# A change to a kernel

A Trainium2 kernel in raw Bass. Each change is traced through the code before it is run; then its result is given, and at the end why.

## The inputs

From the reference program:

~~~python
D_MODEL = 1024
BATCH = 1
SEQ = 2048
DEPTH = 1
HEAD_DIM = 64
N_Q_HEADS = 8
N_KV_HEADS = 2
GQA_GROUP = N_Q_HEADS // N_KV_HEADS
ATTN_WIDTH = N_Q_HEADS * HEAD_DIM
KV_WIDTH = N_KV_HEADS * HEAD_DIM
WINDOW = 128
BLOCK = 128
POOL_WIDTH = D_MODEL - ATTN_WIDTH
POOL_SIZES = (2, 4, 8, 16)
N_POOL_GROUPS = len(POOL_SIZES)
POOL_GROUP_DIM = POOL_WIDTH // N_POOL_GROUPS
IN_WIDTH = ATTN_WIDTH + 2 * KV_WIDTH + POOL_WIDTH
MIX_WIDTH = ATTN_WIDTH + POOL_WIDTH
N_BUCKETS = 32
MAX_DISTANCE = 128
D_FF = -(-8 * D_MODEL // (3 * 256)) * 256
PLE_DIM = 256
EPS = 1e-6
kernel_name = "hymba_swa_sink_pool_hybrid"
_drawn_inputs = setup_inputs
def setup_inputs(seed: int = 0) -> dict:
    key = jax.random.key(seed)
    ks = jax.random.split(key, 20)
    f32 = jnp.float32
    nrm = lambda k, shape, s: jax.random.normal(k, shape, f32) * s
    return {
        "x": nrm(ks[0], (BATCH, SEQ, D_MODEL), 1.0),
        "p": nrm(ks[1], (DEPTH, BATCH, SEQ, PLE_DIM), 1.0),
        "w_in": nrm(ks[2], (DEPTH, D_MODEL, IN_WIDTH), D_MODEL ** -0.5),
        "w_out": nrm(ks[3], (DEPTH, MIX_WIDTH, D_MODEL), MIX_WIDTH ** -0.5),
        "g_attn_norm": 1.0 + nrm(ks[4], (DEPTH, D_MODEL), 0.05),
        "g_q": 1.0 + nrm(ks[5], (DEPTH, HEAD_DIM), 0.05),
        "g_k": 1.0 + nrm(ks[6], (DEPTH, HEAD_DIM), 0.05),
        "attn_sinks": nrm(ks[7], (DEPTH, N_Q_HEADS), 1.0),
        "rel_bias": nrm(ks[8], (N_BUCKETS, N_Q_HEADS), 0.3),
        "w_pool": nrm(ks[9], (DEPTH, N_POOL_GROUPS, POOL_GROUP_DIM, POOL_GROUP_DIM), POOL_GROUP_DIM ** -0.5),
        "pool_scale": 1.0 + nrm(ks[10], (DEPTH, POOL_WIDTH), 0.1),
        "g_ffn_norm": 1.0 + nrm(ks[11], (DEPTH, D_MODEL), 0.05),
        "w_gate": nrm(ks[12], (DEPTH, D_MODEL, D_FF), D_MODEL ** -0.5),
        "w_up": nrm(ks[13], (DEPTH, D_MODEL, D_FF), D_MODEL ** -0.5),
        "w_down": nrm(ks[14], (DEPTH, D_FF, D_MODEL), D_FF ** -0.5),
        "g_ple_norm": 1.0 + nrm(ks[15], (DEPTH, D_MODEL), 0.05),
        "w_ple_gate": nrm(ks[16], (DEPTH, D_MODEL, D_MODEL), D_MODEL ** -0.5),
        "w_ple_proj": nrm(ks[17], (DEPTH, PLE_DIM, D_MODEL), PLE_DIM ** -0.5),
    }
def setup_inputs(seed=0):
    import zlib
    import numpy as np
    out = dict(_drawn_inputs(seed))
    spreads = {}
    factors = {'g_q': 8.0, 'g_k': 8.0, 'attn_sinks': 200.0, 'g_ple_norm': 7.747, 'rel_bias': 3.402}
    for name, (base, spread) in spreads.items():
        noise = np.random.default_rng([zlib.crc32(name.encode()), seed]).standard_normal(out[name].shape)
        drawn = base * np.exp(spread * noise) if base else spread * noise
        out[name] = __import__('jax').numpy.asarray(drawn.astype(out[name].dtype))
    for name, factor in factors.items():
        out[name] = (out[name] * factor).astype(out[name].dtype)
    return out
~~~

## The kernel

This version passes the check below. Parts that the changes do not touch are left out, as marked.

~~~python
import numpy as np
from contextlib import ExitStack
import concourse.bass as bass
from concourse import mybir
F32 = mybir.dt.float32
F32R = mybir.dt.float32r
BF16 = mybir.dt.bfloat16
ALU = mybir.AluOpType
ACT = mybir.ActivationFunctionType
AX = mybir.AxisListType
P = 128
HEAD_DIM = 64
NQ = 8
NKV = 2
PAIRS = NQ // NKV
QW = NQ * HEAD_DIM
# ... lines 17 to 19 left out
POOL_SIZES = (2, 4, 8, 16)
NPOOL = len(POOL_SIZES)
# ... lines 22 to 29 left out
T = 512
NB = T // P
# ... lines 32 to 37 left out
Z_AT = {0: 0, 1: 10, 2: 28, 3: 46}
# ... lines 39 to 73 left out
STEPS = 4 * NB + LAG_PV
SUMS_AT = {3: ((0, 0),), 5: ((1, 0), (1, 1)), 7: ((2, 0),), 8: ((2, 1), (2, 2)), 10: ((3, 0), (3, 1)),
# ... lines 76 to 84 stand in the diff
NORMS = 12
Z_ORDER = (2, 3, 4, 5, 0, 1, 6, 7, 8, 9)
# ... lines 87 to 89 left out
def build(nc, x, p, w_in, w_out, g_attn, g_q, g_k, sinks, rel_bias, w_pool, pool_scale, g_ffn,
          w_gate, w_up, w_down, g_ple, w_ple_gate, w_ple_proj, identity, onehot, edge, out):
    NT, KC = x.shape[0], x.shape[2]
    D = KC * P
    KP = w_ple_proj.shape[0] // P
    band_d = nc.dram_tensor("band", (NQ, BAND), F32, kind="Internal")
    scratch = nc.dram_tensor("band_rows", (NQ, BAND_COPIES * BAND), F32, kind="Internal")
# ... lines 97 to 102 stand in the diff
        sbase = (nc.sbuf_base + 63) // 64 * 64
        def sb(name, shape, kb, dt=F32):
            return nc.alloc_sbuf_tensor_at(name, list(shape), dt, offset=sbase + int(kb * KB))
        def sem(name):
            return ctx.enter_context(nc.semaphore(name))
# ... lines 108 to 125 left out
        probsT_hi = sb("probsT_hi", [P, 4, 2, P], 83.4375, F32R)
        probsT_lo = sb("probsT_lo", [P, 4, 2, P], 87.4375, F32R)
# ... lines 128 to 133 stand in the diff
        h_last = sb("h_last", [P, KC, T], ROWS2)
        qkv0 = sb("qkv0", [P, NB, QKW + KVW], ROWS2)
# ... lines 136 to 139 left out
        w_parts = [sb(f"w_parts{i}", [P, 2, PANEL], at, F32R) for i, at in enumerate((WRAW, WHI, WLO))]
        stage = sb("stage", [P, 4, T], STAGE)
        wp_raw = sb("wp_raw", [P, NPOOL, P], HNT)
# ... lines 143 to 193 left out
        def sb_small(name, shape):
            at = small[0]
# ... lines 196 to 200 left out
        scale_sb = sb_small("scale_sb", [P, NPOOL])
# ... lines 202 to 215 left out
        bank = [ctx.enter_context(nc.psum_tensor(f"bank{i}", [P, T], F32)) for i in range(8)]
        ident_landed, gain_landed, consts = sem("ident_landed"), sem("gains_landed"), sem("consts_landed")
# ... lines 218 to 222 left out
        wp_hi_done, wp_lo_done = sem("wp_hi_done"), sem("wp_lo_done")
        landed = [sem("panel_landed_even"), sem("panel_landed_odd")]
        hi_done, lo_done, panel_used = sem("panel_hi"), sem("panel_lo"), sem("panel_used")
# ... lines 226 to 230 left out
        nhi, nlo, features_half_read = sem("norm_hi"), sem("norm_lo"), sem("first_chunks_read")
# ... lines 232 to 234 left out
        zkv, zq, kvcopied, qcopied, ucopied = (
# ... lines 236 to 241 left out
        logits, scaled, exped, sink_back, rden_done, pnorm = (
            sem("logits"), sem("scaled"), sem("exped"), sem("sinks_put_back"), sem("rden_done"),
            sem("probs_normalised"))
        q_hi_done, k_hi_done, probsT_hi_done = (
            sem("q_T_hi"), sem("k_T_hi"), sem("probs_T_hi"))
# ... lines 247 to 255 stand in the diff
            [sem(f"a_landed{i}") for i in range(4)], sem("a12_again_landed"), sem("a_sums"),
            sem("a_hi"), sem("a_lo"))
# ... lines 258 to 280 left out
        CONSTS = 8 * 16
# ... lines 282 to 298 left out
        def q_used(t):
            return Z_AT[t] + 4
        def kv_used(t):
            return Z_AT[t] + 6
        def qkv_of(s):
            return (qkv0, qkv1)[s % 2]
        def mix_of(s):
# ... lines 306 to 313 stand in the diff
            return bank[6][head_rows(rows), 2 * P * j:2 * P * (j + 1)].rearrange("p (c q) -> p c q", c=2)
        def logits_at(j, c):
            return bank[4 if j == 0 else 7][:, c % 2 * 2 * P:(c % 2 + 1) * 2 * P]
        def h_of(t):
            return h_last if t == NT - 1 else h
# ... lines 319 to 369 left out
        def rows(w, k0, k1, cols):
            v = w.rearrange("(k h p) n -> h p k n", h=2, p=64)
            return [v[part, :, k0:k1, cols] for part in range(2)]
# ... lines 373 to 383 left out
        def _(sp):
            def store_parts(i):
                sp.wait_ge(lo_done, i + 1)
                for part, src in enumerate((panel_hi(i), panel_lo(i))):
                    sp.dma_start(w_split[i - KEPT_FROM, part], src.bitcast(F32)
                                 ).then_inc(parts_stored[i % 2], 16)
            def load_z(t, c):
                if t < 2:
                    load(Z_AT[t] + c, z_panel(t, c))
                elif t == 2 and c == 0:
                    store_parts(SPLIT_END - 2)
# ... lines 395 to 400 stand in the diff
                    sp.wait_ge(sums4, FPAIRS * ((i - ROW_PANELS) // (2 * PLE_P) + 1))
# ... lines 402 to 405 left out
                for dst, src in panel_parts(i, halves):
                    sp.dma_start(dst, src).then_inc(landed[i % 2], 16)
            def z_panel(t, at):
                c = z_panels(t)[at]
                if c < 2:
                    return rows(w_in, 4 * c, 4 * c + 4, slice(QW, QW + 2 * KVW))
                if c < 6:
                    return rows(w_in, 2 * c - 4, 2 * c - 2, slice(0, QW))
                c0 = QW + 2 * KVW + (c - 6) * P
                return rows(w_in, 0, KC, slice(c0, c0 + P))
            def out_panel(c):
                e, r = c // 4, OUT_ORDER[c % 4]
                cols = slice(e * T, (e + 1) * T)
# ... lines 419 to 425 stand in the diff
                e, r = (j - 2) // 4, (j - 2) % 4
                return rows(w_ple_gate, 2 * r, 2 * r + 2, slice(e * T, (e + 1) * T))
# ... lines 428 to 430 left out
            def load_bias():
                sp.wait_ge(band_stored, 32)
                for at in range(0, P, BAND_COPIES):
                    for j in range(2):
                        sp.dma_start(bias[at:at + BAND_COPIES, :, j, :], table(j, at)).then_inc(bias_landed, 16)
# ... lines 436 to 460 left out
            def load_a(half, which):
                if which == 0:
                    sp.wait_ge(n2_stored[0], 64 * (half + 1))
                    sp.wait_ge(n2_stored[1], 64 * (half + 1))
                    if half:
                        sp.wait_ge(panel_used, ple_at(1))
# ... lines 467 to 470 left out
                    dst, src = a21, a_block(half, 1, 0)
                elif which == 1:
                    sp.wait_ge(panel_used, ple_at(1) if half else Z_AT[3] + 18)
                    dst, src = a_raw[0], a_block(half, 0, 0)
                elif which == 2:
# ... lines 476 to 482 stand in the diff
                    sp.wait_ge(panel_used, ple_at(1) if half else Z_AT[3] + 18)
                    dst, src = a_raw[1], a_block(half, 0, 1)
                sp.dma_start(dst[:, :, :], src).then_inc(a_landed[which], 16)
            def load_a12_again(half):
                sp.wait_ge(panel_used, ple_at(1) + PLE_P if half else ROW_PANELS)
# ... lines 488 to 490 left out
            def load_pair(half, c, blocks=(0, 1, 3, 2)):
# ... lines 492 to 496 left out
                elif c == 0:
                    sp.wait_ge(panel_used, ple_at(1) + 2)
# ... lines 499 to 518 left out
            def down_rows(ff, k, e):
                at = (FPAIRS * ff + k) * P
# ... lines 521 to 685 left out
        def _(pool):
# ... lines 687 to 735 left out
            def sum_level(s, g, n):
# ... lines 737 to 739 left out
                lo = 2 * step - 1
# ... lines 741 to 751 left out
            def pool_rest(s, g):
                pool.wait_ge(pool_hi, 4 * s + g + 1)
                nc.gpsimd.tensor_tensor(mix_of(s)[1][:, 4 + g, :], sum_a[:, CARRY:],
                                        mix_of(s)[0][:, 4 + g, :].bitcast(F32),
                                        ALU.subtract).then_inc(pool_lo, 1)
                pool.wait_ge(pooled, 4 * s + g + 1)
                nc.gpsimd.tensor_copy(u[:, g, 0:CARRY], u[:, g, T:T + CARRY]).then_inc(u_carried, 1)
# ... lines 759 to 775 left out
            def z_section(t):
                for half in range(20):
# ... lines 778 to 781 left out
                    if t == 0 and half < 8:
                        for j in {0: (1,), 2: (2, 3), 4: (4, 5), 6: (6, 7)}.get(half, ()):
# ... lines 784 to 788 left out
                        spread_band()
                    if t == 0 and 8 <= half < 15:
# ... lines 791 to 796 stand in the diff
                                add_squares(NORM2[t - 2], k, sq, acc)
                        if half == SUM2_AT + 1:
                            powers(NORM2[t - 2])
                    if half in QK_SQUARES_AT.get(t, {}):
                        squares_qk(t, QK_SQUARES_AT[t][half])
                    if half in QK_POWERS_AT.get(t, {}):
# ... lines 803 to 839 left out
            def late_half(half):
# ... lines 841 to 843 left out
                    powers(NORM3[g])
                for g in (2 * half, 2 * half + 1):
# ... lines 846 to 851 stand in the diff
            def spread_band():
                pool.wait_ge(band_stored, 16)
# ... lines 854 to 872 left out
            pool.wait_ge(out_stored, 128 * NT - 64)
            pool.wait_ge(last_stored, 16 * (NB + 1))
        @block.scalar
        def _(act):
            act.dma_start(gains[:, 0, :], g_attn).then_inc(gain_landed, 16)
            def split(i):
# ... lines 879 to 881 left out
                if i >= 2:
                    act.wait_ge(panel_used, i - 1)
                if KEPT_FROM <= i - 2 < SPLIT_END:
                    act.wait_ge(parts_stored[i % 2], 32 * ((i - 2 - KEPT_FROM) // 2 + 1))
                nc.scalar.activation(panel_hi(i), panel_raw(i), ACT.Copy).then_inc(hi_done, 1)
# ... lines 887 to 895 left out
            def norm_hi(src, k):
                nc.scalar.activation(wide_hi[:, k, :], src, ACT.Copy,
                                     scale=gains[:, 0, k:k + 1]).then_inc(nhi, 1)
# ... lines 899 to 906 left out
            def copy_q(s, b):
# ... lines 908 to 914 left out
                nc.scalar.activation(qkv_of(s)[:, b, 0:QW], bank[b][:, :], ACT.Copy,
                                     scale=rstd[:, NORM1[s], b:b + 1]).then_inc(qcopied, 1)
# ... lines 917 to 925 left out
            def stage_q(s, b):
# ... lines 927 to 930 left out
                nc.scalar.activation(qT_hi[:, :, :].rearrange("p c q -> p (c q)"), bank[6][:, :],
                                     ACT.Copy).then_inc(q_hi_done, 1)
            def exps(n, c):
                i = c % 2
                act.wait_ge(scaled, n + 1)
# ... lines 936 to 944 left out
            def normalise(n, c):
                act.wait_ge(rden_done, n + 1)
                for j in range(2):
                    ins = nc.scalar.activation(scores[:, c, j, 0:2 * P], scores[:, c, j, 0:2 * P], ACT.Copy,
                                               scale=rden[:, c % 2, j:j + 1])
                ins.then_inc(pnorm, 1)
            def copy_probsT(n):
# ... lines 952 to 954 left out
                nc.scalar.activation(probsT_hi[:, :, n % 2, :], bank[5][:, :].rearrange("p (a q) -> p a q", a=4),
                                     ACT.Copy).then_inc(probsT_hi_done, 1)
            def attention_share(n, c):
                if c % 2:
# ... lines 959 to 961 left out
                    for j in range(2):
                        last = nc.scalar.activation(share[head_rows(j), :, :], attended(j, 1 - j), ACT.Copy)
                    last.then_inc(shared, 1)
            def attention_hi(s, n, b, c):
                if c % 2:
                    act.wait_ge(attn_sum, n // 2 + 1)
                    nc.scalar.activation(mix_of(s)[0][:, c - 1:c + 1, bass.ts(b, P)], share[:, :, :],
                                         ACT.Copy).then_inc(attn_hi, 1)
            def pooled_hi(s, g):
# ... lines 971 to 980 stand in the diff
                    stage_q(s, k // PAIRS + 1)
# ... lines 982 to 1000 left out
            def z_section(t):
                for half in range(20):
# ... lines 1003 to 1011 left out
                    if half in Z_SPLIT_AT[t > 0]:
                        split(Z_AT[t] + Z_SPLIT_AT[t > 0][half])
                    if t == 1 and half == 0:
                        act.wait_ge(panel_used, Z_AT[1])
# ... lines 1016 to 1019 left out
                            square(NORM1[0], k, h[:, k, :], sq)
# ... lines 1021 to 1026 stand in the diff
                    if t >= 2:
# ... lines 1028 to 1040 stand in the diff
            def out_section(t):
# ... lines 1042 to 1052 stand in the diff
                        square(NORM1[t + 2], k, stage[:, k % 4, :], sq)
                    if t == 2 and half in SQUARES2_FIRST_AT:
# ... lines 1055 to 1057 left out
                    if t == 3:
                        for k in SQUARES2_LAST_AT.get(half, ()):
# ... lines 1060 to 1075 left out
            def a_part_hi(half, i):
# ... lines 1077 to 1087 left out
                nc.scalar.activation(a_hi[o][:, :, :], a_raw[o][:, :, :],
                                     ACT.Copy).then_inc(a_hi_done, 1)
# ... lines 1090 to 1265 left out
            def ple_section(g):
# ... lines 1267 to 1275 left out
                for e in range(2):
# ... lines 1277 to 1298 left out
                    for b in range(NB):
# ... lines 1300 to 1307 left out
                        for cols in drained(n):
                            nc.scalar.activation(buf[:, cols], bank[(BS1, BS0)[e][b]][:, cols], ACT.Tanh,
                                                 scale=0.5).then_inc(sig, 1)
# ... lines 1311 to 1349 left out
        def _(dve):
# ... lines 1351 to 1410 left out
            def qk_normalise(s, b):
# ... lines 1412 to 1420 left out
                for j in range(NKV):
                    cols = slice(QW + j * HEAD_DIM, QW + (j + 1) * HEAD_DIM)
# ... lines 1423 to 1433 left out
            def stage_k(s, b):
# ... lines 1435 to 1441 left out
                cols = slice((b + 1) * P, (b + 2) * P)
# ... lines 1443 to 1450 left out
            def stage_v(s, b):
# ... lines 1452 to 1455 left out
                hi = vv[:, n % 2, 0:4:3, :]
# ... lines 1457 to 1485 left out
            def attention_sum(n, c):
                if c % 2:
                    dve.wait_ge(shared, n // 2 + 1)
                    for j in range(2):
                        at = (head_rows(j), slice(0, 2), slice(0, P))
                        last = nc.vector.tensor_tensor(share[at], attended(j, j), share[at], ALU.add)
                    last.then_inc(attn_sum, 1)
            def attention_rest(s, n, b, c):
                if c % 2:
                    dve.wait_ge(attn_hi, n // 2 + 1)
                    hi, lo = mix_of(s)
                    at = (slice(0, P), slice(c - 1, c + 1), bass.ts(b, P))
                    nc.vector.tensor_tensor(lo[at], share[:, :, :], hi[at].bitcast(F32),
                                            ALU.subtract).then_inc(attn_lo, 1)
            def pool_mean(s, g):
                dve.wait_ge(level, 10 * s + (g + 1) * (g + 2) // 2)
                if s == 0:
                    nc.vector.tensor_tensor(sum_a[:, CARRY:2 * CARRY], sum_a[:, CARRY:2 * CARRY],
                                            edge_sb[:, g, :], ALU.mult).then_inc(edged, 1)
                    dve.wait_ge(edged, g + 1)
                nc.vector.scalar_tensor_tensor(out=sum_a[:, CARRY:], in0=sum_a[:, CARRY:],
                                               scalar=1.0 / POOL_SIZES[g], in1=u[:, g, CARRY:],
                                               op0=ALU.mult, op1=ALU.subtract).then_inc(pooled, 1)
# ... lines 1509 to 1535 left out
            def hosted(kind, t, half, panel):
                if QK0_AT.get((kind, t)) == half:
                    s = {"z": 0 if t == 1 else 3, "o": t + 1}[kind]
                    carry_k(s)
                    stage_k(s, 0)
# ... lines 1541 to 1553 stand in the diff
                else:
                    dve.wait_ge(panel_used, OUT_AT[t] + 4 * e + 4)
# ... lines 1556 to 1560 left out
            def constants():
                dve.wait_ge(consts, CONSTS)
                nc.vector.tensor_scalar(out=neg_sink[:, :, :], in0=sink[:, :, :], scalar1=-1.0, scalar2=None,
                                        op0=ALU.mult).then_inc(constants_made, 1)
                nc.vector.scalar_tensor_tensor(out=gk[:, :], in0=gk[:, :], scalar=HEAD_DIM ** -0.5,
                                               in1=gq[:, :], op0=ALU.mult, op1=ALU.mult).then_inc(constants_made, 1)
                nc.vector.memset(scores[:, :, :, 0:P], -MASKED).then_inc(constants_made, 1)
                dve.wait_ge(wp_hi_done, 1)
                nc.vector.tensor_tensor(wp_lo[:, :, :], wp_raw[:, :, :], wp_hi[:, :, :].bitcast(F32),
                                        ALU.subtract).then_inc(wp_lo_done, 1)
# ... lines 1571 to 1574 left out
            def z_section(t):
                for half in range(20):
# ... lines 1577 to 1601 left out
                    for b in COPY_KV_AT.get(half, ()):
# ... lines 1603 to 1607 left out
                    for g in U_COPY_AT[t > 0].get(half, ()):
                        copy_u(t, g)
                    if half in QK_MEAN_AT.get(t, {}):
# ... lines 1611 to 1619 stand in the diff
                    dve.wait_ge(a_landed[0], 16 * (half + 1))
                    dve.wait_ge(a_landed[2], 16 * (half + 1))
                    if half:
                        dve.wait_ge(ple_mul, 8)
# ... lines 1624 to 1630 stand in the diff
                    dve.wait_ge(a_landed[1], 16 * (half + 1))
                    nc.vector.tensor_tensor(a_raw[4][:, :, :], a_raw[0][:, :, :], a21[:, :, :],
                                            ALU.subtract).then_inc(a_sum, 1)
                elif i == 2:
                    dve.wait_ge(a_sum, 5 * half + 1)
                    nc.vector.tensor_tensor(a_raw[2][:, :, :], a_raw[3][:, :, :], a_raw[0][:, :, :],
                                            ALU.subtract).then_inc(a_sum, 1)
                elif i == 3:
                    dve.wait_ge(a12_landed, 16 * (half + 1))
                    dve.wait_ge(a_lo_done, OPS * half + 3)
                    nc.vector.tensor_tensor(a_raw[6][:, :, :], a_raw[6][:, :, :],
                                            a_hi[2][:, :, :].bitcast(F32), ALU.subtract).then_inc(a_sum, 1)
                else:
                    dve.wait_ge(a_sum, 5 * half + 4)
                    nc.vector.tensor_tensor(a_raw[6][:, :, :], a_raw[6][:, :, :],
                                            a_lo[2][:, :, :].bitcast(F32), ALU.subtract).then_inc(a_sum, 1)
            def a_rest(half, o):
                dve.wait_ge(a_hi_done, OPS * half + A_ORDER.index(o) + 1)
                nc.vector.tensor_tensor(a_lo[o][:, :, :], a_raw[o][:, :, :],
                                        a_hi[o][:, :, :].bitcast(F32),
                                        ALU.subtract).then_inc(a_lo_done, 1)
            def t_sum(half, c, i):
# ... lines 1653 to 1655 left out
                if i == 0:
# ... lines 1657 to 1661 left out
                    elif c == 0:
                        dve.wait_ge(panel_used, ROW_PANELS)
                    nc.vector.tensor_tensor(ta[:, :, :], b12, b11,
                                            ALU.subtract).then_inc(t_done, 1)
# ... lines 1666 to 1677 left out
            def ring_part_lo(half, m):
                dve.wait_ge(ring_hi_done, OPS * FPAIRS * half + m + 1)
                hi, lo = ring_of(half, m)
# ... lines 1681 to 1866 left out
            def norm3_lo(g, b):
                dve.wait_ge(nhi, 32 + 4 * g + b + 1)
                at = (slice(None), slice(2 * b, 2 * b + 2))
# ... lines 1870 to 1900 left out
            def ple_section(g):
# ... lines 1902 to 1905 left out
                for e in range(2):
# ... lines 1907 to 1934 left out
                    for b in range(NB):
# ... lines 1936 to 1938 left out
                        for piece, cols in enumerate(drained(n)):
# ... lines 1940 to 1945 left out
                            nc.vector.scalar_tensor_tensor(out=v, in0=buf[:, cols], scalar=0.5, in1=v,
                                                           op0=ALU.mult, op1=ALU.add).then_inc(ple_out, 1)
# ... lines 1948 to 1951 left out
            def out_section(t):
                for half in range(16):
# ... lines 1954 to 1982 left out
                            add_out(t, e, 3)
# ... lines 1984 to 1991 stand in the diff
            split(0)
            z_section(0)
            for t in range(NT - 1):
                z_section(t + 1)
                out_section(t)
            out_section(NT - 1)
# ... lines 1998 to 2003 left out
        def _(pe):
            mm = nc.tensor.matmul
# ... lines 2006 to 2010 left out
            def rows_half(i, part, xh, xl, ks, banks, first, last, signal, free=None, width=T,
# ... lines 2012 to 2014 left out
                for b in (2 * part, 2 * part + 1):
# ... lines 2016 to 2023 left out
                    for kk, k in enumerate(ks):
                        cols = slice(kk * width, (kk + 1) * width)
# ... lines 2026 to 2033 left out
            def columns_half(i, part, xh, xl, ks, banks, first, last, signal, free=None, behind_first=None,
# ... lines 2035 to 2037 left out
                for b in (2 * part, 2 * part + 1):
# ... lines 2039 to 2044 left out
                    dst = bank[banks[b]][:, :]
                    for kk, k in enumerate(ks):
                        cols = slice(kk * T + b * P, kk * T + (b + 1) * P)
# ... lines 2048 to 2055 left out
            def features_half(i, part, xh, xl, dst, behind_first=None, rows_free=False):
                if part == 0:
                    panel_ready(i)
                for k in range(4 * part, 4 * part + 4):
                    if k % 4 == 2 and behind_first is not None:
                        behind_first()
                    cols = slice(k * P, (k + 1) * P)
# ... lines 2063 to 2081 left out
            def transpose_k(s, b):
# ... lines 2083 to 2086 left out
                nc.tensor.transpose(bank[5][:, 0:P], qkn[:, QW:QKW], ident[:, :]).then_inc(tqk, 1)
            def transpose_q(s, b):
                done = 8 * s + max(2 * b - 2, 0)
                if done:
                    pe.wait_ge(attn_sum, done)
# ... lines 2092 to 2097 left out
            def logits_of(n, c):
# ... lines 2099 to 2102 left out
                if n:
                    pe.wait_ge(scaled, n)
                for r in (c, c + 1):
                    for q, kv, at in ((qT_hi, kT_hi, 0), (qT_hi, kT_lo, 1), (qT_lo, kT_hi, 2)):
                        for j in range(2):
                            rows = head_rows(j)
# ... lines 2109 to 2111 left out
            def transpose_probs(s, k):
# ... lines 2113 to 2117 left out
                for part in range(2):
                    for j in range(2):
                        at = (2 * part + j) * P
                        ins = nc.tensor.transpose(bank[5][:, at:at + P],
                                                  scores[:, c, j, part * P:(part + 1) * P], ident[:, :])
                ins.then_inc(probs_T, 1)
            def attend(n, c):
                if c % 2 == 0:
# ... lines 2126 to 2133 stand in the diff
                for j in range(2):
                    dst = bank[6][:, 2 * P * j:2 * P * (j + 1)]
                    for part in range(2):
# ... lines 2137 to 2139 left out
                        mm(dst, v, ph, start=part == 0, stop=False)
                        ins = mm(dst, v, pl, start=False, stop=part == 1)
# ... lines 2142 to 2159 left out
            def hosted(kind, t, half):
                if QK0_AT.get((kind, t)) == half:
                    s = {"z": 0 if t == 1 else 3, "o": t + 1}[kind]
                    if s == 0:
                        pe.wait_ge(summed, NORM1[1] + 1)
                        pe.wait_ge(kvcopied, NB)
                    transpose_k(s, 0)
                    transpose_q(s, 0)
                for s, k in hosted_steps(kind, t, half):
                    attention_step(s, k)
            def put_off(kind, t, half):
                if half == 0:
                    kind, t, half = ("o", t - 2, 16) if kind == "z" else ("z", t + 1, 20)
                for s, k in hosted_steps(kind, t, half - 1):
# ... lines 2174 to 2198 stand in the diff
                    if t == 0 and half >= 16:
                        place, part = 8 + half % 2, half // 2 - 8
                    c, i = z_panels(t)[place], Z_AT[t] + place
# ... lines 2202 to 2213 left out
                    elif c < 6:
                        def free(b):
                            if t == 1:
                                pe.wait_ge(ucopied, b + 1)
# ... lines 2218 to 2224 left out
                    else:
                        if part == 0:
                            pe.wait_ge(kvcopied if t else qcopied, 4 * t + c - 5)
# ... lines 2228 to 2231 left out
                    if t == 0 and half == 5:
                        pe.wait_ge(consts, CONSTS)
                        pe.wait_ge(constants_set, 2)
                        mm(bank[6][0:NQ, 0:3 * P], rel_sb[:, :], onehot_sb[:, :], start=True,
                           stop=True).then_inc(band_bank, 1)
                    if t == 0 and half == 7:
# ... lines 2238 to 2245 stand in the diff
                        turn_squares(NORM2[t - 2], acc, bank[6])
                    if t >= 2 and half == SPREAD2_AT:
                        pe.wait_ge(attn_sum, 8 * (t - 1) + 5)
                        turn_rstd(NORM2[t - 2], bank[6])
# ... lines 2250 to 2258 stand in the diff
                for half in range(16):
                    c, part = half // 2, half % 2
                    e, r = c // 4, OUT_ORDER[c % 4]
                    first, last = c % 4 == 0, c % 4 == 3
                    def free(b):
                        if first and e == 1:
# ... lines 2265 to 2282 stand in the diff
                    if t == 3 and half == SUM2_LAST_AT:
                        pe.wait_ge(scaled, 64)
# ... lines 2285 to 2289 left out
            def product_half(half, c, o, g):
# ... lines 2291 to 2318 left out
                dst = bank[3 * g + (0, 1, 0, 2, 0, 0, 2)[o]]
                fresh = o in (0, 1, 3)
                wh, wl = ring_of(half, m)
                for k in ks:
                    cols = slice(k * P, (k + 1) * P)
# ... lines 2324 to 2339 left out
            def down_step_of(half, s):
# ... lines 2341 to 2347 left out
                for b in range(NB):
# ... lines 2349 to 2355 left out
                    dst = bank[banks[b]][:, :]
                    cols = slice(b * P, (b + 1) * P)
# ... lines 2358 to 2417 left out
def bucket_of(dist):
    n = np.maximum(dist, 0)
    exact = N_BUCKETS // 2
    far = exact + (np.log(np.maximum(n, 1).astype(np.float64) / exact)
                   / np.log(MAX_DISTANCE / exact) * (N_BUCKETS - exact)).astype(np.int64)
    return np.where(n < exact, n, np.minimum(far, N_BUCKETS - 1))
def kernel(**inputs):
# ... lines 2425 to 2427 left out
    names = ["x", "p", "w_in", "w_out", "g_attn_norm", "g_q", "g_k", "attn_sinks", "rel_bias", "w_pool",
             "pool_scale", "g_ffn_norm", "w_gate", "w_up", "w_down", "g_ple_norm", "w_ple_gate",
             "w_ple_proj"]
# ... lines 2431 to 2437 stand in the diff
        elif name in ("g_attn_norm", "g_ffn_norm", "g_ple_norm"):
            a = np.ascontiguousarray(a[0].reshape(-1, P).T)
# ... lines 2440 to 2442 left out
    dist = 2 * P - 1 - np.arange(3 * P)
    inside = (dist >= 0) & (dist < WINDOW)
    row = np.where(inside, bucket_of(dist), N_BUCKETS)
    arrays["onehot"] = (row[None, :] == np.arange(N_BUCKETS + 1)[:, None]).astype(np.float32)
# ... lines 2447 to 2460 left out
~~~

## The check

Each version is built for the chip and then run in the instruction-level simulator with its race detector on. The run must end, and the outputs must be finite and agree with the reference within bounds. A version can fail by a data race, a semaphore race, a deadlock, NaN or inf, wrong values, a read of memory that it has not written, or a refusal by the build. The simulator fills memory that was never written with NaN and refuses most reads of bytes that still belong to an earlier tile.

## Change 1, to the kernel above

~~~diff
--- before.py
+++ after.py
@@ -76,9 +76,9 @@
            11: ((3, 2),), 12: ((3, 3),)}
 MEAN_AT = {4: 0, 6: 1, 9: 2, 13: 3}
 REST_AT = {5: 0, 7: 1, 10: 2, 14: 3}
-POOL_Z, POOL_Z_COPY = {14: (0,), 16: (1,), 17: (2,), 18: (3,)}, {15: (0,), 17: (1,), 18: (2,), 19: (3,)}
-POOL_O2, POOL_O2_COPY = {9: (0,), 13: (1,), 15: (2,)}, {9: (0,), 13: (1,), 15: (2,)}
-POOL_O3, POOL_O3_COPY = {0: (3,)}, {0: (3,)}
+POOLED_HI_AT, POOLED_LO_AT = {10: 0, 11: 1, 12: 2, 13: 3}, {11: 0, 12: 1, 13: 2, 14: 3}
+POOLED_AT, POOLED_COPY_AT = {13: 0, 14: 1, 15: 2, 16: 3}, {14: 0, 15: 1, 16: 2, 17: 3}
+POOLED_STORE_AT = {16: (0, 1), 17: (2,), 18: (3,)}
 NORM1 = {0: 0, 1: 1, 2: 2, 3: 4}
 NORM2 = {0: 3, 1: 5, 2: 6, 3: 7}
 NORM3 = {0: 8, 1: 9, 2: 10, 3: 11}
@@ -97,6 +97,7 @@
     h1_d = nc.dram_tensor("h1_T", (NT, P, KC, T), F32, kind="Internal")
     w_split = nc.dram_tensor("w_split", (SPLIT_END - KEPT_FROM, 2, P, PANEL), F32, kind="Internal")
     hnT_d = nc.dram_tensor("ffn_in_T", (NT, P, KC, T), F32, kind="Internal")
+    w_mixed = nc.dram_tensor("w_pool_out", (NPOOL * P, D), F32, kind="Internal")
     hid_d = nc.dram_tensor("hidden_T", (2, 2, 2, FPAIRS, P, T), F32, kind="Internal")
     ctx = ExitStack()
     with ctx:
@@ -128,6 +129,10 @@
         wp_hi = sb("wp_hi", [P, NPOOL, P], 91.9375, F32R)
         wp_lo = sb("wp_lo", [P, NPOOL, P], 93.9375, F32R)
         kT_hi = sb("kT_hi", [P, (NB + 1) * P], RING0, F32R)
+        wo_raw = [sb(f"wo_raw{g}", [P, D], 22 + 4 * g) for g in range(NPOOL)]
+        wo_lo = [sb(f"wo_lo{g}", [P, D], 22 + 4 * g, F32R) for g in range(NPOOL)]
+        wo_hi = [sb(f"wo_hi{g}", [P, D], at, F32R) for g, at in enumerate((83.4375, 87.4375, 38, 72.3125))]
+        mixed = [sb(f"mixed{g}", [P, D], 18 + 4 * g) for g in range(NPOOL)]
         wide_hi = sb("wide_hi", [P, KC, T], WIDE, F32R)
         wide_lo = sb("wide_lo", [P, KC, T], WIDE + 16, F32R)
         h = sb("h", [P, KC, T], ROWS)
@@ -247,9 +252,11 @@
         probs_T, probsT_copied, pv, shared, attn_sum, attn_hi, attn_lo = (
             sem("probs_T"), sem("probsT_copied"), sem("pv"), sem("low_share"), sem("attn_sum"),
             sem("attn_hi"), sem("attn_lo"))
-        level, edged, pooled, pool_hi, pool_lo, y_done, y_hi, y_lo, u_carried = (
+        level, edged, pooled, pool_hi, pool_lo, u_carried = (
             sem("pool_level"), sem("pool_edge"), sem("pooled"), sem("pool_hi"), sem("pool_lo"),
-            sem("pool_y"), sem("pool_y_hi"), sem("pool_y_lo"), sem("u_carried"))
+            sem("u_carried"))
+        mixed_bank, mixed_copied, mixed_stored = (
+            sem("pool_out_banks"), sem("pool_out_copied"), sem("pool_out_stored"))
         outp, out_added, h1_stored, h_landed = (
             sem("out_banks"), sem("out_added"), sem("h1_stored"), sem("h_landed"))
         a_landed, a12_landed, a_sum, a_hi_done, a_lo_done = (
@@ -306,8 +313,8 @@
             return (wide_hi, wide_lo) if s == NT - 1 else (mix_hi, mix_lo)
         def hosted_steps(kind, t, half):
             return [(s, k) for s, steps in HOST.get((kind, t), ()) for k in steps.get(half, ())]
-        def pool_bank(s, g):
-            return bank[(7 if g == 3 else 6) if s == NT - 1 else g % 2]
+        def mixed_bank_of(g, e):
+            return bank[((4, 6), (7, 5))[g % 2][e]]
         def head_rows(j):
             return slice(HEAD_DIM * j, HEAD_DIM * (j + 1))
         def attended(j, rows):
@@ -395,6 +402,8 @@
                     store_parts(SPLIT_END - 1)
             def load_out(t, c):
                 if t == 0:
+                    if c == 0:
+                        sp.wait_ge(mixed_stored, 16 * NPOOL)
                     load(OUT_AT[t] + c, out_panel(c))
             def load(i, halves):
                 if i in (ple_at(0), ple_at(0) + 1, ple_at(2), ple_at(2) + 1):
@@ -419,7 +428,7 @@
                 if r < 2:
                     heads = w_out[0:QW, :].rearrange("(j c p) n -> j p c n", j=2, p=HEAD_DIM)
                     return [heads[j, :, 2 * r:2 * r + 2, cols] for j in range(2)]
-                return rows(w_out, 2 * r, 2 * r + 2, cols)
+                return rows(w_mixed[:, :], 2 * r - 4, 2 * r - 2, cols)
             def late_panel(j):
                 if j < 2:
                     return rows(w_ple_proj, 0, KP, slice(j * T, (j + 1) * T))
@@ -476,7 +485,6 @@
                     if half:
                         sp.wait_ge(panel_used, ple_at(1))
                     else:
-                        sp.wait_ge(y_done, 16)
                         sp.wait_ge(attn_lo, 32)
                     dst, src = a_raw[5], a_block(half, 1, 1)
                 else:
@@ -791,6 +799,11 @@
                         add_squares(NORM1[1], half - 7, sq, acc)
                     if t == 0 and half == 18:
                         powers(NORM1[1])
+                    if t == 0:
+                        for g in POOLED_STORE_AT.get(half, ()):
+                            store_mixed(g)
+                    if t == 1 and half == 1:
+                        pool.wait_ge(mixed_stored, 16 * NPOOL)
                     if t >= 2:
                         for k in SQUARES2_AT.get(half, ()):
                             if k:
@@ -846,6 +859,9 @@
                     for k in range(KC):
                         if g < NT - 1 or k < NB:
                             store_out(g, k)
+            def store_mixed(g):
+                pool.wait_ge(mixed_copied, 2 * g + 2)
+                pool.dma_start(w_mixed[g * P:(g + 1) * P, :], mixed[g][:, :]).then_inc(mixed_stored, 16)
             def store_band():
                 pool.wait_ge(band_built, 1)
                 pool.dma_start(band_d[:, :], band[:, :]).then_inc(band_stored, 16)
@@ -971,10 +987,16 @@
                 act.wait_ge(pooled, 4 * s + g + 1)
                 nc.scalar.activation(mix_of(s)[0][:, 4 + g, :], sum_a[:, CARRY:],
                                      ACT.Copy).then_inc(pool_hi, 1)
-            def pool_y_hi(s, g):
-                act.wait_ge(y_done, 4 * s + g + 1)
-                nc.scalar.activation(mix_of(s)[0][:, 4 + g, :], pool_bank(s, g)[:, :], ACT.Copy,
-                                     scale=scale_sb[:, g:g + 1]).then_inc(y_hi, 1)
+            def pooled_rows_hi(g):
+                if g == 0:
+                    act.wait_ge(consts, CONSTS + 16 * NPOOL)
+                nc.scalar.activation(wo_hi[g][:, :], wo_raw[g][:, :], ACT.Copy,
+                                     scale=scale_sb[:, g:g + 1]).then_inc(wp_hi_done, 1)
+            def copy_mixed(g):
+                for e in range(2):
+                    act.wait_ge(mixed_bank, 2 * g + e + 1)
+                    nc.scalar.activation(mixed[g][:, e * T:(e + 1) * T], mixed_bank_of(g, e)[:, :],
+                                         ACT.Copy).then_inc(mixed_copied, 1)
             def attention_step(s, k):
                 if k % PAIRS == PAIRS - 1 and k < 3 * PAIRS:
                     stage_k(s, k // PAIRS + 1)
@@ -1021,6 +1043,8 @@
                     if t == 0 and half == 7:
                         act.wait_ge(consts, CONSTS)
                         nc.scalar.activation(wp_hi[:, :, :], wp_raw[:, :, :], ACT.Copy).then_inc(wp_hi_done, 1)
+                        for g in range(NPOOL):
+                            act.dma_start(wo_raw[g][:, :], w_out[QW + g * P:QW + (g + 1) * P, :]).then_inc(consts, 16)
                     if t == 0 and 8 <= half < 16:
                         act.wait_ge(first_x[(half - 8) // 2], 32)
                         square(NORM1[1], half - 8, x1[:, half - 8, :], sq)
@@ -1028,13 +1052,16 @@
                         for k in SQUARES2_AT.get(half, ()):
                             act.wait_ge(out_added, 8 * (t - 2) + k + 1)
                             square(NORM2[t - 2], k, h[:, k, :], sq)
-                    if t:
-                        for g in POOL_Z_COPY.get(half, ()):
-                            pool_y_hi(t - 1, g)
+                    if t == 1 and half == 1:
+                        act.wait_ge(mixed_stored, 16 * NPOOL)
                     for b in COPY_Q_AT[t > 0].get(half, ()):
                         copy_q(t, b)
+                    if t == 0 and half in POOLED_HI_AT:
+                        pooled_rows_hi(POOLED_HI_AT[half])
                     if half == SPREAD1_AT + 1:
                         copy_spread1(t)
+                    if t == 0 and half in POOLED_COPY_AT:
+                        copy_mixed(POOLED_COPY_AT[half])
                     if t >= 2 and half == SPREAD2_AT + 1:
                         copy_spread2(t - 2, bank[6])
                     hosted("z", t, half)
@@ -1042,11 +1069,11 @@
                 for half in range(16):
                     if half % 2 == 0 and OUT_AT[t] + half // 2 + 1 < ROW_PANELS:
                         split(OUT_AT[t] + half // 2 + 1)
-                    for g in {2: POOL_O2_COPY, 3: POOL_O3_COPY}.get(t, {}).get(half, ()):
-                        pool_y_hi(3, g)
                     if t < 2 and half in CHUNK_AT:
                         k = CHUNK_AT[half]
                         act.wait_ge(x_landed[k % 4], 16 * (2 * t + k // 4 + 1))
+                        if k == 0:
+                            act.wait_ge(panel_used, Z_AT[t + 1] + 10)
                         norm_hi(stage[:, k % 4, :], k)
                     if t < 2 and half - 1 in CHUNK_AT:
                         k = CHUNK_AT[half - 1]
@@ -1541,13 +1568,12 @@
                     stage_q(s, 0)
                 for n, (s, k) in enumerate(hosted_steps(kind, t, half)):
                     attention_step(s, k, panel if n == 0 else None)
-            def pool_y_rest(s, g):
-                dve.wait_ge(y_hi, 4 * s + g + 1)
-                hi, lo = mix_of(s)
-                nc.vector.scalar_tensor_tensor(out=lo[:, 4 + g, :], in0=pool_bank(s, g)[:, :],
+            def pooled_rows_lo(g):
+                dve.wait_ge(wp_hi_done, g + 2)
+                nc.vector.scalar_tensor_tensor(out=wo_lo[g][:, :], in0=wo_raw[g][:, :],
                                                scalar=scale_sb[:, g:g + 1],
-                                               in1=hi[:, 4 + g, :].bitcast(F32), op0=ALU.mult,
-                                               op1=ALU.subtract).then_inc(y_lo, 1)
+                                               in1=wo_hi[g][:, :].bitcast(F32), op0=ALU.mult,
+                                               op1=ALU.subtract).then_inc(wp_lo_done, 1)
             def add_out(t, e, b):
                 if b < HALF_SUMS:
                     dve.wait_ge(outp, 2 * HALF_SUMS * t + HALF_SUMS * e + b + 1)
@@ -1611,9 +1637,10 @@
                         qk_mean(t, QK_MEAN_AT[t][half])
                     if half == {0: 19, 3: 17}.get(t):
                         qk_normalise(t, 0)
-                    if t:
-                        for g in POOL_Z_COPY.get(half, ()):
-                            pool_y_rest(t - 1, g)
+                    if t == 0 and half in POOLED_LO_AT:
+                        pooled_rows_lo(POOLED_LO_AT[half])
+                    if t == 1 and half == 1:
+                        dve.wait_ge(mixed_stored, 16 * NPOOL)
                     hosted("z", t, half, Z_AT[t] + half // 2 + 1 if half % 2 == 0 and late else None)
             def a_sums(half, i):
                 if i == 0:
@@ -1624,7 +1651,7 @@
                     else:
                         dve.wait_ge(u_carried, 16)
                         dve.wait_ge(probs_T, 64)
-                        dve.wait_ge(y_done, 16)
+                        dve.wait_ge(pool_lo, 16)
                     nc.vector.tensor_tensor(a_raw[3][:, :, :], a21[:, :, :], a_raw[5][:, :, :],
                                             ALU.add).then_inc(a_sum, 1)
                 elif i == 1:
@@ -1984,8 +2011,6 @@
                     if t == 3 and half == 15:
                         ring_part_lo(0, 1)
                     hosted("o", t, half, OUT_AT[t] + half // 2 + 1 if due and late else None)
-                    for g in {2: POOL_O2_COPY, 3: POOL_O3_COPY}.get(t, {}).get(half, ()):
-                        pool_y_rest(3, g)
             dve.wait_ge(gain_landed, 48)
             norm_lo(0, h[:, 0, :])
             norm_lo(1, h[:, 1, :])
@@ -2126,8 +2151,6 @@
                     return
                 if c == 1:
                     pe.wait_ge(vstaged, n // 4 + 1)
-                if n >= 48 and n % 16 in (7, 11, 13):
-                    pe.wait_ge(y_lo, {7: 13, 11: 14, 13: 15}[n % 16])
                 pe.wait_ge(probsT_copied, n + 1)
                 if n // 2:
                     pe.wait_ge(attn_sum, n // 2)
@@ -2174,25 +2197,18 @@
                     if next_block(k):
                         return lambda: transpose_probs(s, k)
                 return None
-            def pool_y(s, g):
-                pe.wait_ge(pool_lo, 4 * s + g + 1)
-                if s == NT - 1:
-                    if g == 3:
-                        pe.wait_ge(scaled, 64)
-                    else:
-                        pe.wait_ge(attn_sum, 8 * s + (3, 5, 6)[g])
-                elif g < 2:
-                    pe.wait_ge(ucopied, 4 * (s + 1) + g + 1)
-                else:
-                    pe.wait_ge(y_lo, 4 * s + g - 1)
-                if s == 0 and g == 0:
-                    pe.wait_ge(wp_lo_done, 1)
-                xh, xl = mix_of(s)
-                dst = pool_bank(s, g)
-                mm(dst[:, :], wp_hi[:, g, :], xh[:, 4 + g, :], start=True, stop=False)
-                mm(dst[:, :], wp_hi[:, g, :], xl[:, 4 + g, :], start=False, stop=False)
-                mm(dst[:, :], wp_lo[:, g, :], xh[:, 4 + g, :], start=False, stop=True
-                   ).then_inc(y_done, 1)
+            def mix_rows(g):
+                pe.wait_ge(wp_lo_done, g + 2)
+                if g == 0:
+                    pe.wait_ge(kvcopied, NB)
+                elif g >= 2:
+                    pe.wait_ge(mixed_copied, 2 * g - 2)
+                for e in range(2):
+                    dst, cols = mixed_bank_of(g, e), slice(e * T, (e + 1) * T)
+                    mm(dst[:, :], wp_hi[:, g, :], wo_hi[g][:, cols], start=True, stop=False)
+                    mm(dst[:, :], wp_hi[:, g, :], wo_lo[g][:, cols], start=False, stop=False)
+                    mm(dst[:, :], wp_lo[:, g, :], wo_hi[g][:, cols], start=False, stop=True
+                       ).then_inc(mixed_bank, 1)
             def z_section(t):
                 for half in range(20):
                     place, part = half // 2, half % 2
@@ -2238,8 +2254,10 @@
                         pe.wait_ge(ident_landed, 16)
                         turn_squares(NORM1[0], acc, bank[7])
                     if t == 0 and half == 17:
-                        pe.wait_ge(kvcopied, 2)
+                        pe.wait_ge(mixed_copied, 2 * NPOOL)
                         turn_squares(NORM1[1], acc, bank[5])
+                    if t == 0 and half in POOLED_AT:
+                        mix_rows(POOLED_AT[half])
                     hosted("z", t, half)
                     if t >= 2 and half == SUM2_AT:
                         pe.wait_ge(attn_sum, 8 * (t - 1) + 3)
@@ -2250,9 +2268,6 @@
                     if half == SPREAD1_AT:
                         pe.wait_ge(kvcopied if t else qcopied, 4 * t + 4)
                         turn_rstd(NORM1[t], bank[3])
-                    if t:
-                        for g in POOL_Z.get(half, ()):
-                            pool_y(t - 1, g)
             def out_section(t):
                 at = OUT_AT[t]
                 xh, xl = mix_of(t)
@@ -2265,18 +2280,14 @@
                             pe.wait_ge(out_added, 8 * t + b + 1)
                         elif first and t < 3:
                             pe.wait_ge(ucopied, 4 * t + 4 + b + 1)
-                            if b < 2:
-                                pe.wait_ge(y_lo, 4 * t + 3 + b)
                         elif first:
                             pe.wait_ge(out_added, 8 * 2 + 4 + b + 1)
                     if e == 0 and r >= 2 and part == 0:
-                        pe.wait_ge(y_lo, 4 * t + 2 * r - 2)
+                        pe.wait_ge(pool_lo, 4 * t + 2 * r - 2)
                     if e == 0 and r < 2 and part == 0:
                         pe.wait_ge(attn_lo, 8 * t + 7 + r)
                     columns_half(at + c, part, xh, xl, (2 * r, 2 * r + 1), (0, 1, 2, 3), first, last, outp,
                               behind_first=put_off("o", t, half), before=free)
-                    for g in {2: POOL_O2, 3: POOL_O3}.get(t, {}).get(half, ()):
-                        pool_y(3, g)
                     if t < 2 and half == SUM1_AT:
                         pe.wait_ge(qstaged, 4 * t + 5)
                         turn_squares(NORM1[t + 2], acc, bank[6])
@@ -2431,7 +2442,9 @@
     arrays = {}
     for name in names:
         a = np.ascontiguousarray(inputs[name])
-        if name == "x":
+        if name == "w_pool":
+            a = np.ascontiguousarray(a[0].transpose(0, 2, 1))
+        elif name == "x":
             a = np.ascontiguousarray(a[0].reshape(-1, T, a.shape[2] // P, P).transpose(0, 3, 2, 1))
         elif name == "p":
             a = np.ascontiguousarray(a[0, 0].reshape(-1, T, a.shape[3] // P, P).transpose(0, 3, 2, 1))
~~~

### Trace

1. Hunks in order.
 - Tables: the POOL_* schedules become POOLED_* schedules, used at t = 0.
 - DRAM `w_mixed` (512 x D) added.
 - SBUF aliases: `wo_raw`/`wo_lo` at 22+4g KB, `wo_hi` at 83.4375, 87.4375, 38, 72.3125, `mixed` at 18+4g; 4 KB each.
 - Semaphores: three y_* go, three mixed_* arrive.
 - `mixed_bank_of`: banks 4,6 for even g and 7,5 for odd g.
 - SP: `load_out` waits `mixed_stored`; pool rows of the out panel come from `w_mixed`; `load_a` which = 2 loses `y_done`.
 - Pool: `store_mixed`, plus a wait in z(1).
 - ACT: `pooled_rows_hi`, `copy_mixed`, four DMAs on `consts`, a wait before `norm_hi`, a wait in z(1).
 - DVE: `pooled_rows_lo`, a wait in z(1), `pool_lo` for `y_done` in `a_sums`.
 - PE: `mix_rows` for `pool_y`; y_lo waits removed; half 17 waits `mixed_copied`.
 - Host: `w_pool` transposed.

2. Algebra. Formerly y[e] = scale[e] * sum_d wp[d,e] pooled[d], then y times w_out. The new product is sum_e wp[d,e] scale[e] w_out[e,n], contracted over e on the partitions. A matmul computes lhsT.T @ rhs, so lhsT must be [e,d]; `a[0].transpose(0, 2, 1)` supplies that. `scale=scale_sb[:, g:g + 1]` is per partition e, matching row QW + g*128+e of w_out. The out panel reads `2 * r - 4, 2 * r - 2`: r = 2 gives blocks 0,1 and r = 3 gives 2,3, paired with chunks 4..7. Values agree.

3. Unpacking. The first semaphore tuple has six names and six `sem` calls; the second three and three. The count is unchanged.

4. `consts` gets 64 more. Can a wait for CONSTS = 128 be met by the new DMAs? ACT issues them after its own `act.wait_ge(consts, CONSTS)` at half 7, so all 128 earlier increments have arrived. The reader waits 128+64 = 192, the full total, so no partial count stands for one DMA.

5. hi/lo chain. `wp_hi_done`: wp_hi gives 1, then g = 0..3 give 2..5. `wp_lo_done`: `constants()` gives 1, then 2..5. DVE for g waits `g + 2`, so the ACT read of `wo_raw[g]` is complete before `wo_lo[g]` overwrites it at the same address. The in-place `scalar_tensor_tensor` has equal input and output patterns, so each element is read for its own place. It has two SBUF tensors starting at partition 0, a legal form. PE waits `wp_lo_done, g + 2`, which covers wo_lo, wo_hi through DVE's wait, and wp_lo.

6. Overlap of `mixed` with `wo_lo`. mixed[1] is 22..26 KB, the bytes of wo_lo[0]; mixed[3] is 30..34, wo_lo[2]. `copy_mixed(1)` waits `mixed_bank` 3, which comes from a matmul of g = 1. On TensorE matmuls complete in program order, so g = 0's reads of wo_lo[0] are over. For g = 3 the wait is 7, after g = 2's six matmuls. mixed[0] at 18..22 meets no wo tile.

7. PSUM banks. g = 0 writes 4,6 after `pe.wait_ge(kvcopied, NB)`; g = 1 writes 7,5; g = 2 waits `mixed_copied` 2, both copies of g = 0; g = 3 waits 4, both copies of g = 1. Bank 7 earlier held `turn_squares(NORM1[0], ...)`, whose result feeds the row scales that the kv copies presumably use, hence before kvcopied 4. Bank 6 held the band at half 5; its reader is left out. Each matmul triple starts with start=True in its own bank, so no open group is cleared. Half 17 writes bank 5 after `mixed_copied` 8, the last copy.

8. Does PE/ACT/DVE waiting close a cycle? PE half 13 needs DVE half 11 and kvcopied 4; ACT half 14 needs PE half 13; PE half 14 needs DVE half 12, and so on. PE half 15 needs ACT half 14's copies; PE half 16 needs ACT half 15's; ACT half 17 needs PE half 16; PE half 17 needs ACT half 17. Each points back or to the same half. One suspicion remains: ACT splits at the head of a half. split(10) waits `panel_used` 9, and place 8 has its second part at PE half 18. If it stood at ACT half 17, ahead of copy_mixed(3), PE half 17 would never pass. Z_SPLIT_AT is left out; panel 10 is first needed in z(1), so nothing printed forces it so early. PE half 16 also needs qcopied 3 for place 8; `copy_q` stands before `copy_mixed` within a half.

9. Pool store. `store_mixed(g)` waits 2g+2, both halves of mixed[g]; each DMA adds 16, and waits ask for the full 64. SP waits 64 before the first out panel, so the DRAM read follows the write. Only `t == 0` loads from here in the printed lines; later out panels come from the stored splits.

10. Release of the borrowed SBUF. ACT, DVE and Pool all wait mixed_stored 64 at z(1) half 1. That implies all copies, hence all matmul reads of wo_hi. probsT_hi and probsT_lo are written by attention steps hosted from z(1) on. Who owns 18..42 KB and 72.3125..76.3125 during z(0) and half 0 of z(1) is in left-out lines, so no overlap can be asserted.

11. Waits leaving with `pool_y`. In `attend`, the y_lo wait guarded bank 6 against pool_y's result; that writer is gone. In `free(b)`, `y_lo` guarded banks 0,1, whose pool_y use is gone; `ucopied` remains. The out matmul now reads pooled chunks: r = 2 waits pool_lo 4t+2, r = 3 waits 4t+4. `pool_rest` itself waits `pool_hi`, so both parts are final.

12. `norm_hi` overwrites wide_hi, still read by z(t+1). The y_done wait that held ACT late in z is gone. The new `act.wait_ge(panel_used, Z_AT[t + 1] + 10)` gives 20 for t = 0 and 38 for t = 1, exactly the end of z(1) and z(2). PE reaches these before the out section, so the wait can be met. wide_lo needs DVE's `norm_lo` to follow nhi; its body is left out.

13. mix_hi reuse. pooled_hi(1) runs in z(2) while out(0) read mix_hi. That write was there before and is not moved; it preceded the removed y copy, so no wait of the y path guarded it.

14. The a_raw side. `a_sums` now waits pool_lo 16, the last read of sum_a by `pool_rest`, together with u_carried 16. SP's a_raw[5] drops y_done 16 and keeps attn_lo 32. Which bytes did y_done guard? If the wp tiles, their last reader is now mix_rows(3) in z(0), long before; if sum_a, the release might be missing. a_raw's offsets are left out; a_raw[3] is the tile whose write DVE holds behind u_carried and pool_lo.

15. Weighing. No printed line shows a fault. The riskiest new access is mixed[1..3] written over wo_lo while the products run, closed by `act.wait_ge(mixed_bank, 2 * g + e + 1)` and in-order matmul completion. Residual risk lies in the unseen owners of the borrowed bytes, the a_raw[5] release and the place of split(10). The forecast is a pass.

Verdict before the run: it passes the check (chance of passing: 77 in 100).

### Result

The version passed the check. It also gave the right result on a Trainium2 chip.

## Why change 1 passed

A near version failed with a data race:

~~~text
RaceCondition: Single-core race (core 0)
WRITE(wide_hi_87) without proper synchronization with prior op READ(wide_hi_87) which is PE instruction #1580, but this WRITE is only synchronized with PE instructions through #1577.
Prior Instruction I-12356 :  PE Matmult out=[dt.float32@bank3_set:[[512, 128], [1, 512]]] in=[dt.float32r@wide_hi_87_set:[[4096, 128], [1, 512]], dt.float32r@w_parts0_96_set+1024:[[2048, 128], [1, 128]]] start_tensor_calc=False stop_tensor_calc=False tile_size=(128, 128) tile_position=(0, 0) 
[cut]
~~~

From that version to this one:

~~~diff
--- before.py
+++ after.py
@@ -1073,4 +1073,6 @@
                         k = CHUNK_AT[half]
                         act.wait_ge(x_landed[k % 4], 16 * (2 * t + k // 4 + 1))
+                        if k == 0:
+                            act.wait_ge(panel_used, Z_AT[t + 1] + 10)
                         norm_hi(stage[:, k % 4, :], k)
                     if t < 2 and half - 1 in CHUNK_AT:
~~~

The place that the near version breaks is the ACT write `norm_hi(stage[:, k % 4, :], k)` in `out_section`. It refills `wide_hi` with later input while PE may still be reading it for z(t+1).

In the kernel before the change the table `POOL_Z` ran `pool_y(t - 1, 3)` at the end of PE half 18, and ACT's `pool_y_hi(t - 1, 3)` at half 19 waited for its `y_done`. The change removes that wait as a side effect of moving the pool product. What replaces it is `act.wait_ge(panel_used, Z_AT[t + 1] + 10)`: 20 for t = 0 and 38 for t = 1, so every panel of that z section is finished.

The near version lacks exactly this wait. Its message names a write to `wide_hi` against a PE read ordered only through #1577, while the reader is #1580. The read has no offset into `wide_hi`, a 512-wide moving operand and 128 weight columns, so it is likely the k = 0 matmul of a `features_half`, and bank3 points to the last pool group, place 9, half 18. That is just what the old `y_done` covered. The colliding write is likely `norm_hi` at k = 0.

The deciding rule, from the message, is that a write by one engine must be synchronised with every earlier read of the same bytes by another engine; being issued later does not suffice.

The trace in hindsight. The forecast was right. Step 12 decided it: it saw that the `y_done` wait holding ACT had gone and named `act.wait_ge(panel_used, Z_AT[t + 1] + 10)` with the right values, 20 and 38. 

Step 15 ranked the `mixed` over `wo_lo` overlap as riskiest; the near run shows the `wide_hi` refill was the place that broke. Steps 8, 10, 12 and 14 left doubts in unprinted lines: the place of split(10), the owners of the borrowed bytes, `norm_lo`, and the release of `a_raw[5]`. The pass means the checker found no fault there; the lines themselves remain unseen. The chip run gave the right result, which does not by itself prove the ordering.

To carry over. When a block that moves to another section is removed, list each wait that goes with it and find which later write on the same engine it was also ordering, such as the refill of an operand buffer that PE still reads.
